# A change to a kernel

A Trainium2 kernel in Tile for eight cores. Each change is traced through the code before it is run; then its result is given, and at the end why.

## The inputs

From the reference program:

~~~python
D_MODEL = 1024
BATCH = 1
SEQ = 256
DEPTH = 1
MIX_WIDTH = D_MODEL
MOBA_HEAD_DIM = 64
MOBA_WIDTH = MIX_WIDTH // 2
MOBA_HEADS = MOBA_WIDTH // MOBA_HEAD_DIM
MOBA_BLOCK = 256
MOBA_TOPK = 3
MOBA_Q_CHUNK = 64
GDN_HEAD_DIM = 128
GDN_WIDTH = MIX_WIDTH - MOBA_WIDTH
GDN_HEADS = GDN_WIDTH // GDN_HEAD_DIM
GDN_CONV = 4
GDN_CHUNK = 64
N_GROUPS = 4
EXPERTS_PER_GROUP = 8
EXPERT_TOPK = 2
EXPERT_FF = D_MODEL // 4
RMS_EPS = 1e-6
IN_SPLITS = (MOBA_WIDTH, MOBA_WIDTH, MOBA_WIDTH, 3 * GDN_WIDTH, GDN_WIDTH, GDN_HEADS, GDN_HEADS)
IN_PROJ_WIDTH = 3 * MOBA_WIDTH + 4 * GDN_WIDTH + 2 * GDN_HEADS
kernel_name = 'hybrid_moba_gdn_hmoe'
_drawn_inputs = setup_float32
def setup_float32(seed: int = 0) -> dict:
    key = jax.random.key(0)
    ks = jax.random.split(key, 16)
    f32 = jnp.float32
    D = D_MODEL
    x = jax.random.normal(ks[0], (BATCH, SEQ, D), f32)
    attn_norm = 1.0 + 0.02 * jax.random.normal(ks[1], (DEPTH, D), f32)
    w_in = jax.random.normal(ks[2], (DEPTH, D, IN_PROJ_WIDTH), f32) * D ** -0.5
    conv_w = jax.random.normal(ks[3], (DEPTH, GDN_CONV, 3 * GDN_WIDTH), f32) * GDN_CONV ** -0.5
    A_log = jnp.log(jax.random.uniform(ks[4], (DEPTH, GDN_HEADS), f32, 1.0, 16.0))
    dt = jnp.exp(jax.random.uniform(ks[5], (DEPTH, GDN_HEADS), f32, np.log(1e-3), np.log(1e-1)))
    dt_bias = dt + jnp.log(-jnp.expm1(-dt))
    gdn_norm = 1.0 + 0.02 * jax.random.normal(ks[6], (DEPTH, GDN_HEAD_DIM), f32)
    w_out = jax.random.normal(ks[7], (DEPTH, MIX_WIDTH, D), f32) * MIX_WIDTH ** -0.5
    ffn_norm = 1.0 + 0.02 * jax.random.normal(ks[8], (DEPTH, D), f32)
    w_group = jax.random.normal(ks[9], (DEPTH, D, N_GROUPS), f32) * D ** -0.5
    w_router = jax.random.normal(ks[10], (DEPTH, D, N_GROUPS * EXPERTS_PER_GROUP), f32) * D ** -0.5
    w_gate = jax.random.normal(ks[11], (DEPTH, N_GROUPS, EXPERTS_PER_GROUP, D, EXPERT_FF), f32) * D ** -0.5
    w_up = jax.random.normal(ks[12], (DEPTH, N_GROUPS, EXPERTS_PER_GROUP, D, EXPERT_FF), f32) * D ** -0.5
    w_down = jax.random.normal(ks[13], (DEPTH, N_GROUPS, EXPERTS_PER_GROUP, EXPERT_FF, D), f32) * EXPERT_FF ** -0.5
    final_norm = 1.0 + 0.02 * jax.random.normal(ks[14], (D,), f32)
    return {'x': x, 'attn_norm': attn_norm, 'w_in': w_in, 'conv_w': conv_w, 'A_log': A_log,
            'dt_bias': dt_bias, 'gdn_norm': gdn_norm, 'w_out': w_out, 'ffn_norm': ffn_norm,
            'w_group': w_group, 'w_router': w_router, 'w_gate': w_gate, 'w_up': w_up,
            'w_down': w_down, 'final_norm': final_norm}
def setup_float32(seed=0):
    import zlib
    import numpy as np
    out = dict(_drawn_inputs(seed))
    spreads = {}
    factors = {'gdn_norm': 3.486, 'final_norm': 8.219, 'ffn_norm': 3.303}
    for name, (base, spread) in spreads.items():
        noise = np.random.default_rng([zlib.crc32(name.encode()), seed]).standard_normal(out[name].shape)
        drawn = base * np.exp(spread * noise) if base else spread * noise
        out[name] = __import__('jax').numpy.asarray(drawn.astype(out[name].dtype))
    for name, factor in factors.items():
        out[name] = (out[name] * factor).astype(out[name].dtype)
    return out
def setup_inputs():
    return {k: jnp.asarray(v).astype(jnp.bfloat16) for k, v in setup_float32(0).items()}
~~~

## The kernel

This version passes the check below. Parts that the changes do not touch are left out, as marked.

~~~python
import contextlib
import ml_dtypes
import numpy as np
import concourse.bass as bass
from concourse import mybir
F32 = mybir.dt.float32
BF = mybir.dt.bfloat16
FH = mybir.dt.float16
OP = mybir.AluOpType
AF = mybir.ActivationFunctionType
AX = mybir.AxisListType
ET = mybir.EngineType
GROUP = [list(range(8))]
NEG = -1.0e30
CAP = 32
EPS = 1e-6
OFF = 512.0
def input_shard_spec():
    return {
        "w_gate": (None, ("core_a", "core_b"), "hbm", None, None),
        "w_up": (None, ("core_a", "core_b"), "hbm", None, None),
        "w_down": (None, ("core_a", "core_b"), "hbm", None, None),
    }
# ... lines 24 to 35 left out
    for tt in range(2):
# ... lines 37 to 43 left out
def kernel(tc, ins, outs):
# ... lines 45 to 48 left out
    ctab = nc.inline_tensor(carr)
    def mm(o, l, r, start=True, stop=True, tp=None):
        t.matmul(o, lhsT=l, rhs=r, start=start, stop=stop, tile_position=tp)
    with tc.sbuf_pool(name="sb", bufs=1) as sb, contextlib.ExitStack() as es:
        def T(name, shape, dt=F32):
            return sb.tile(shape, dt, name=name)
        id_ = T("id_", [128, 128], BF)
        ident = id_[:]
        x_nat = T("x_nat", [128, 2, 1024], BF)
# ... lines 58 to 60 left out
        w_q = T("w_q", [128, 8, 128], BF)
        w_v = T("w_v", [128, 8, 128], BF)
        w_n = T("w_n", [128, 8, 128], BF)
        w_ab = T("w_ab", [128, 8, 2, 4], BF)
        w_a2 = T("w_a2", [128, 8, 2, 1], BF)
        w_m = T("w_m", [128, 8, 128], BF)
# ... lines 67 to 78 left out
        fnv = ins["final_norm"].rearrange("(q c) -> q c", q=4)
        def wload(eng, dst, off, n):
            eng.dma_start(out=dst, in_=w_in[:, :, bass.ds(off, n)])
        cvs = T("cvs", [4, 1536], BF)
        ones = T("ones", [128, 128], BF)
        ones32 = T("ones32", [128, 128])
        nhalf = T("nhalf", [128, 2])
        phalf = T("phalf", [128, 2])
        idz = T("idz", [128, 256])
        raws = {nm: T("raw_" + nm, [128, 260]) for nm in ("gk", "gq", "gv")}
        with tc.manual_schedule(engines={ET.SP, ET.Activation, ET.Pool, ET.DVE}):
            v.memset(ones[:], 1.0)
            v.memset(ones32[:], 1.0)
            v.memset(nhalf[:], -0.5)
            v.memset(phalf[:], 0.5)
# ... lines 94 to 111 left out
            head = pid_g // 2
            nc.gpsimd.dma_start(out=gnr[:], in_=ins["gdn_norm"][0:1, bass.ds((pid_g % 2) * 64, 64)].partition_broadcast(128))
            nc.gpsimd.dma_start(out=vec[8:16], in_=ins["ffn_norm"][0].rearrange("(k p) -> k p", p=128))
            wload(nc.sync, w_k[:], 2048 + h128, 128)
            wload(nc.sync, w_q[:], 1536 + h128, 128)
            wload(nc.sync, w_n[:, :, 64:128], 3072 + pid * 64, 64)
            wload(nc.sync, w_n[:, :, 0:64], 1024 + pid * 64, 64)
            nc.sync.dma_start(out=ct[:], in_=ctab[:, :])
            wload(nc.sync, w_v[:], 2560 + h128, 128)
            nc.sync.dma_start(out=wr[:, :, 0:4], in_=ins["w_group"][0].rearrange("(k p) c -> p k c", p=128))
            nc.sync.dma_start(out=wr[:, :, 4:36], in_=ins["w_router"][0].rearrange("(k p) c -> p k c", p=128))
            wload(nc.sync, w_m[:, :, 0:64], pid * 64, 64)
            wload(nc.sync, w_m[:, :, 64:128], 512 + pid * 64, 64)
            nc.sync.dma_start(out=w_row[0:64], in_=ins["w_out"][0][bass.ds(pid * 64, 64), :])
            nc.sync.dma_start(out=w_row[64:128], in_=ins["w_out"][0][bass.ds(512 + pid * 64, 64), :])
            nc.sync.dma_start(out=x_sl[:], in_=ins["x"][0].rearrange("(t p) d -> p t d", p=128)[:, :, bass.ds(pid * 128, 128)])
            for a in range(2):
                nc.sync.dma_start(out=w_o[64 * a : 64 * a + 64], in_=wov[a][:, :, bass.ds(pid * 128, 128)])
# ... lines 130 to 132 left out
            for e in range(3):
                nc.sync.dma_start(out=wd[:, e], in_=ins["w_down"][0, 0, e].rearrange("(k p) d -> p k d", p=128))
        def C(name, a=0, n=None):
            o, w = coff[name]
            return ct[:, o + a : o + (n if n is not None else w)]
        id32 = idz[:, 0:128]
        def pow_(o, i, e=nhalf):
            g.tensor_tensor(o, i, e[:, 0 : i.shape[1]], OP.pow)
        psA = tc.psum_pool(name="ps", bufs=1)
        es.enter_context(tc.manual_schedule(engines={ET.PE, ET.Activation, ET.DVE, ET.Pool}))
        with psA as ps:
            def P(name, shape=None, dt=F32, tag="b"):
                return ps.tile(shape or [128, 512], dt, name=name, tag=tag, bufs=5 if tag == "b" else 1)
            def warmup(n, name):
                p = P(name, tag="kk")
                for _ in range(n):
                    mm(p[:, 0:128], ones[:], ones[:])
            warm = T("warm", [128, 1])
            s.activation(warm[:], ones32[:, 0:1], AF.Tanh)
            warmup(22, "wu0")
            ssx = T("ssx", [128, 2])
            junk = T("junk", [128, 2, 1024], BF)
            s.activation(junk[:, 0], x_nat[:, 0], AF.Square, scale=1.0 / 32, accum_out=ssx[:, 0:1])
            v.scalar_tensor_tensor(junk[:, 1], x_nat[:, 1], 1.0 / 1024, x_nat[:, 1], OP.mult, OP.mult, accum_out=ssx[:, 1:2])
            xh = T("xh", [128, 8, 256], FH)
            pvec = P("pvec", [128, 64], BF, tag="h0")
            xTp = [P(f"xTp{i}", [128, 2, 256], BF) for i in range(4)]
            anf = T("anf", [128, 8])
            for tt in range(2):
                for k in range(8):
                    k = (0, 2, 1, 3, 4, 6, 5, 7)[k] if tt else k
                    t.transpose(xTp[k // 2][:, k % 2, tt * 128 : tt * 128 + 128], x_nat[:, tt, k * 128 : k * 128 + 128], ident)
                    if tt == 1 and k == 0:
                        t.transpose(pvec[:, 0:8], vec[0:8], id_[0:8, 0:8])
                        s.activation(anf[:], pvec[:, 0:8], AF.Copy)
            g.tensor_scalar(ssx[:], ssx[:], EPS, 0.0, OP.add, OP.add)
            g.tensor_copy(w_a2[:], w_ab[:, :, :, bass.ds(head, 1)])
            rx = T("rx", [128, 2])
            pow_(rx[:], ssx[:])
            hrx = T("hrx", [128, 2])
            g.tensor_scalar(hrx[:], rx[:], 0.5, 0.0, OP.mult, OP.add)
            rx8 = T("rx8", [128, 2])
            adf = T("adf", [128, 2, 1])
            id16 = T("id16", [128, 128], FH)
            v.tensor_copy(id32, ident)
            cv = T("cv", [4, 3, 128], BF)
            dr = T("dr", [128, 2, 128])
            def mkh(k):
                if (k // 2) % 2:
                    v.tensor_scalar(xh[:, k], xTp[k // 2][:, k % 2], anf[:, k : k + 1], None, OP.mult)
                else:
                    s.activation(xh[:, k], xTp[k // 2][:, k % 2], AF.Copy, scale=anf[:, k : k + 1])
            KO = (0, 2, 1, 3, 4, 6, 5, 7)
            for k in KO:
                mkh(k)
            for tt in range(2):
                g.tensor_scalar(dr[:, tt], id32, rx[:, tt : tt + 1], 0.0, OP.mult, OP.add)
            g.tensor_copy(cv[:], cvs[:].rearrange("p (i c) -> p i c", i=3)[:, :, bass.ds(head * 128, 128)])
            def projT(p, w, ks_=range(8)):
                for k in ks_:
                    if p is pgk:
                        k = KO[k]
                    mm(p[:, 0:256], w[:, k], xh[:, k], start=k == 0, stop=k == 7)
            RB = T("RB", [128, 256])
            pab = [P(f"pab{i}", tag=f"h{i}") for i in range(2)]
            pgk = P("pgk")
            def abp(k):
                k = KO[k]
                for tt in range(2):
                    mm(pab[tt][:, 0:2], xh[:, k, tt * 128 : tt * 128 + 128], w_a2[:, k, :, 0], start=k == 0, stop=k == 7)
            g.tensor_copy(adf[:], adr[:, :, bass.ds(head, 1)])
            g.tensor_copy(id16[:], ident)
            pdu = P("pdu", tag="kk")
            rbp = P("rbp", tag="kk")
            pvec2 = P("pvec2", [128, 64], BF)
            def dum(n):
                for _ in range(n):
                    mm(pdu[:, 0:256], ident, x_nat[:, 0, 0:256])
            dum(2)
            for k in range(8):
                projT(pgk, w_k, [k])
                if k < 3:
                    dum(1)
                if k >= 1:
                    abp(k - 1)
            abp(7)
            mm(rbp[:, 0:256], ones32[:], dr[:].rearrange("p a b -> p (a b)"))
            for i in range(3):
                t.transpose(pvec2[:, 4 * i : 4 * i + 4], cv[:, i], id_[0:4, 0:4])
            eA = T("eA", [128, 1])
            s.activation(eA[:], adf[:, 0], AF.Exp)
            s.activation(RB[:], rbp[:, 0:256], AF.Copy)
            vf = T("vf", [128, 16])
            s.activation(vf[:, 0:12], pvec2[:, 0:12], AF.Copy)
            cwf = vf[:, 0:12]
            fnt = T("fnt", [128, 16])
            fnf = fnt[:, 8:16]
            i8 = T("i8", [128, 128], BF)
            tk32 = T("tk32", [128, 128])
            mA = T("mA", [128, 2])
            g.tensor_scalar(mA[:], eA[:].to_broadcast([128, 2]), -1.0, 0.0, OP.mult, OP.add)
            pgq = P("pgq")
            projT(pgq, w_q)
            pgv = P("pgv")
            projT(pgv, w_v)
            tb = T("tb", [128, 2])
            gab = T("gab", [128, 2])
            gre = T("gre", [128, 2])
            gm = T("gm", [128, 2, 2])
            for tt in range(2):
                c = slice(tt, tt + 1)
                s.activation(gab[:, c], pab[tt][:, 0:1], AF.Abs, scale=rx[:, c], bias=adf[:, 1])
            s.activation(gm[:, 0], gab[:], AF.Exp, scale=-1.0)
            for tt in range(2):
                c = slice(tt, tt + 1)
                s.activation(gre[:, c], pab[tt][:, 0:1], AF.Relu, scale=rx[:, c], bias=adf[:, 1])
            s.activation(gm[:, 1], gre[:], AF.Exp, scale=mA[:, 0:1])
            for tt in range(2):
                c = slice(tt, tt + 1)
                s.activation(tb[:, c], pab[tt][:, 1:2], AF.Tanh, scale=hrx[:, c])
            dec = T("dec", [128, 2])
            g.tensor_scalar(dec[:], gm[:, 0], 1.0, 0.0, OP.add, OP.add)
            g.tensor_tensor(dec[:], dec[:], mA[:], OP.pow)
            dd = T("dd", [128, 2, 128])
            def mkdd():
                for tt in range(2):
                    v.tensor_scalar(dd[:, tt], id32, dec[:, tt : tt + 1], gm[:, 1, tt : tt + 1], OP.mult, OP.mult)
            bsel = T("bsel", [128, 2])
            g.tensor_scalar(bsel[:], tb[:], 1.0, 0.5, OP.add, OP.mult)
            acts = {}
            def tap(nm, i, j):
                rw = raws[nm]
                c = T("c_" + nm, [128, 256]) if j == 0 else acts["c" + nm]
                acts["c" + nm] = c
                w = cwf[:, 4 * i + j : 4 * i + j + 1]
                d = c if j == 0 else T(f"d{j}_" + nm, [128, 256])
                s.activation(d[:], rw[:, 1 + j : 257 + j], AF.Copy, scale=w)
                if j:
                    g.tensor_tensor(c[:], c[:], d[:], OP.add)
            HS = [slice(0, 128), slice(128, 256)]
            nk = T("nk", [128, 2])
            fk = T("fk", [128, 2])
            def tapv(nm, i, tt, j):
                if nm not in acts:
                    acts[nm] = [T("c_" + nm, [128, 256]), T("th_" + nm, [128, 256]), T("a_" + nm, [128, 256])]
                ck = acts[nm][0]
                o = tt * 128
                w = cwf[:, 4 * i + j : 4 * i + j + 1]
                src = raws[nm][:, 1 + j + o : 129 + j + o]
                if j == 0:
                    v.tensor_scalar(ck[:, HS[tt]], src, w, None, OP.mult)
                else:
                    v.scalar_tensor_tensor(ck[:, HS[tt]], src, w, ck[:, HS[tt]], OP.mult, OP.add)
            def rawv(nm, p, tt):
                v.tensor_tensor(raws[nm][:, 4 + tt * 128 : 132 + tt * 128], p[:, HS[tt]], RB[:, HS[tt]], OP.mult)
            def tanhv(nm, tt):
                s.activation(acts[nm][1][:, HS[tt]], acts[nm][0][:, HS[tt]], AF.Tanh, scale=0.5)
            def siluv(nm, tt):
                v.scalar_tensor_tensor(acts[nm][2][:, HS[tt]], acts[nm][1][:, HS[tt]], 1.0, acts[nm][0][:, HS[tt]], OP.add, OP.mult)
            kk = P("kk", tag="kk")
            kd = [kk[:, 0:128], kk[:, 128:256]]
            rg = P("rg")
            rg0 = P("rg0", tag="h0")
            zv = T("zv", [128, 2, 128])
            st = {"mv": zv}
            for tt in range(2):
                rawv("gk", pgk, tt)
            for j in range(4):
                for tt in range(2):
                    tapv("gk", 1, tt, j)
            ks = acts["gk"][2]
            for tt in range(2):
                tanhv("gk", tt)
            tq = T("tq", [128, 256])
            s.activation(tq[:], pgq[:, 0:256], AF.Copy)
            g.tensor_tensor(raws["gq"][:, 4:260], tq[:], RB[:], OP.mult)
            mkdd()
            for tt in range(2):
                siluv("gk", tt)
            mm(rg0[:, HS[0]], ones32[:], dd[:, 0])
            pnat = P("pnat")
            def pn(tt, ks_=range(8)):
                for k in ks_:
                    mm(pnat[:, HS[tt]], xh[:, k, HS[tt]], w_n[:, k, 0:128], start=k == 0, stop=k == 7)
            for tt in range(2):
                mm(kd[tt], ks[:, HS[tt]], ks[:, HS[tt]])
            mm(rg[:, HS[1]], ones32[:], dd[:, 1])
            early = {
                "Pa": lambda: pn(0, range(4)),
                "Pb": lambda: pn(0, range(4, 8)),
                "Pe": lambda: pn(1, range(4)),
                "Pf": lambda: pn(1, range(4, 8)),
                "Mz": lambda: projT(st["m"], w_m, range(4)),
                "T0": lambda: tap("gq", 0, 0),
                "T1": lambda: tap("gq", 0, 1),
                "T2": lambda: tap("gq", 0, 2),
                "T3": lambda: tap("gq", 0, 3),
                "M0": lambda: projT(st["m"], w_m, range(4, 6)),
                "M1": lambda: projT(st["m"], w_m, range(6, 8)),
            }
            SCHED = ["Pa Pb Pe Pf", "Mz M0 M1 T0 T1 T2 T3", "v0 c", "ff", "es q2 n128", "n32", "v10", "v11 wc0", "v12 v13", "m", "v2", "m2 sk nd1", "e01 s0", "s1", "s2 zv0 q3", "nd0 s3 v3", "k01 s4 nd", "k0 vt", "w0", "nn", "k1 zv1 z1 z2 k2", "", "k3 k4", "k5", "w1 pt", "w2 w3 pv", "", "wc2 xs"]
            for n in SCHED[0].split():
                early[n]()
            st["m"] = P("pm")
            E = T("E", [128, 384])
            Nh = [T(f"Nh{i}", [128, 128], FH) for i in range(2)]
# ... lines 339 to 362 left out
            N = T("N", [128, 128])
            Nn = T("Nn", [128, 128])
            Nd = T("Nd", [128, 2, 128])
            Ns = [T(f"Ns{i}", [128, 128], FH) for i in range(2)]
            Nl = [T(f"Nl{i}", [128, 128], FH) for i in range(2)]
            g16 = T("g16", [128, 128], FH)
            sk = T("sk", [128, 2])
            vn = T("vn", [128, 2, 128])
            PQ = T("PQ", [128, 384])
            eq = T("eq", [128, 2])
            nat = T("nat", [128, 2, 128])
            zg = T("zg", [128, 2, 64])
            qT = T("qT", [64, 256])
            kT = T("kT", [64, 256])
            def f_q2():
                c = acts["cgq"]
                th = T("th_gq", [128, 256])
                s.activation(th[:], c[:], AF.Tanh, scale=0.5)
                a = T("a_gq", [128, 256])
                g.tensor_tensor(th[:], th[:], c[:], OP.mult)
                g.tensor_tensor(a[:], th[:], c[:], OP.add)
                acts["gq"] = a
            def f_q3():
                qsq = T("qsq", [128, 256])
                s.activation(qsq[:], acts["gq"][:], AF.Square)
                st["qsq"] = qsq
            def f_v0():
                v.tensor_tensor(raws["gv"][:, 4:260], pgv[:, 0:256], RB[:], OP.mult)
            av = [T("c_gv", [128, 256]), T("th_gv", [128, 256]), T("a_gv", [128, 256])]
            def f_v1(j):
                w = cwf[:, 8 + j : 9 + j]
                src = raws["gv"][:, 1 + j : 257 + j]
                if j == 0:
                    s.activation(av[0][:], src, AF.Copy, scale=w)
                else:
                    v.scalar_tensor_tensor(av[0][:], src, w, av[0][:], OP.mult, OP.add)
            def f_v2():
                s.activation(av[1][:], av[0][:], AF.Tanh, scale=0.5)
            def f_v3():
                v.scalar_tensor_tensor(av[2][:], av[1][:], 1.0, av[0][:], OP.add, OP.mult)
            def f_zv(tt):
                return lambda: s.activation(zv[:, tt], pnat[:, HS[tt]], AF.Copy, scale=rx[:, tt : tt + 1])
            def f_es():
                g.tensor_tensor(Es[:, 0], E[:, 0:128], id32, OP.subtract)
                g.tensor_tensor(Es[:, 1], E[:, 256:384], id32, OP.subtract)
            def f_z1():
                zt = T("zt", [128, 2, 64])
                s.activation(zt[:], zv[:, :, 64:128], AF.Tanh, scale=0.5)
                gnf = T("gnf", [128, 64])
                g.tensor_scalar(gnf[:], gnr[:], 0.5, 0.0, OP.mult, OP.add)
                g.tensor_tensor(zg[:], zv[:, :, 64:128], gnf[:].unsqueeze(1).to_broadcast([128, 2, 64]), OP.mult)
                st["zt"] = zt
            def f_z2():
                v.scalar_tensor_tensor(zg[:], st["zt"][:], 1.0, zg[:], OP.add, OP.mult)
            def f_m():
                s.activation(qT[:], st["m"][0:64, 0:256], AF.Copy)
            def f_m2():
                v.tensor_tensor(kT[:], st["m"][64:128, 0:256], RB[64:128], OP.mult)
            def f_qk(b):
                def f():
                    qs = acts["gq"]
                    if b == 0:
                        st["qk"] = P("qk")
                    p = st["qk"]
                    if b < 3:
                        mm(p[:, b * 128 : b * 128 + 128], ks[:, (b // 2) * 128 : (b // 2) * 128 + 128], qs[:, ((b + 1) // 2) * 128 : ((b + 1) // 2) * 128 + 128])
                    else:
                        for tt in range(2):
                            mm(p[:, 384 + tt : 385 + tt], st["qsq"][:, tt * 128 : tt * 128 + 128], ones32[:, 0:1])
                return f
            def f_qk2():
                p = st["qk"]
                v.tensor_scalar(eq[:], p[:, 384:386], 128 * EPS / 4, 128 * EPS * EPS, OP.mult, OP.add)
                v.scalar_tensor_tensor(PQ[:, 0:256], p[:, 0:256], fk[:, 0:1], E[:, 0:256], OP.mult, OP.mult)
            def f_qk3():
                v.scalar_tensor_tensor(PQ[:, 256:384], st["qk"][:, 256:384], fk[:, 1:2], E[:, 256:384], OP.mult, OP.mult)
            def f_vt():
                vs = av[2]
                p = P("vtp")
                for tt in range(2):
                    t.transpose(p[:, tt * 128 : tt * 128 + 128], vs[:, tt * 128 : tt * 128 + 128], id32)
                for tt in range(2):
                    s.activation(vn[:, tt], p[:, tt * 128 : tt * 128 + 128], AF.Copy, scale=sk[:, tt : tt + 1])
            def f_sc(b):
                def f():
                    if b == 0:
                        st["sc"] = P("sc")
                    sc = st["sc"]
                    q, k = (b + 1) // 2, b // 2
                    o = sc[:, b * 128 : b * 128 + 128]
                    mm(o, qT[:, q * 128 : q * 128 + 128], kT[:, k * 128 : k * 128 + 128], stop=b == 1)
                    if b != 1:
                        mm(o, ident, C("causal"), start=False)
                return f
            def f_sc2():
                sc = st["sc"]
                mx = T("mx", [128, 2])
                v.tensor_reduce(mx[:, 0:1], sc[:, 0:128], AX.X, OP.max)
                v.tensor_reduce(mx[:, 1:2], sc[:, 128:384], AX.X, OP.max)
                nmx = T("nmx", [128, 2])
                v.scalar_tensor_tensor(nmx[:], mx[:], -0.125, rx[:], OP.mult, OP.mult)
                st["nmx"] = nmx
            def f_sc3():
                sc = st["sc"]
                nmx = st["nmx"]
# ... lines 468 to 473 left out
            def f_pt():
                ptp = P("ptp")
                for b in range(3):
                    t.transpose(ptp[:, b * 128 : b * 128 + 128], st["pe"][:, b * 128 : b * 128 + 128], id32)
                pT = T("pT", [128, 384])
                s.activation(pT[:], ptp[:, 0:384], AF.Copy)
                st["pT"] = pT
                v.reciprocal(st["rr"][:], st["rs"][:])
            def f_pv():
                pT, mv, rr = st["pT"], st["mv"], st["rr"]
                p = P("pam")
                mm(p[:, 0:64], pT[:, 0:128], mv[:, 0, 0:64])
                mm(p[:, 64:128], pT[:, 128:256], mv[:, 0, 0:64], stop=False)
                mm(p[:, 64:128], pT[:, 256:384], mv[:, 1, 0:64], start=False)
                for tt in range(2):
                    v.tensor_scalar(nat[:, tt, 0:64], p[:, tt * 64 : tt * 64 + 64], rr[:, tt : tt + 1], None, OP.mult)
# ... lines 490 to 494 left out
            def f_wc0():
                wrf = T("wrf", [128, 8, 36])
                g.tensor_tensor(wrf[:], wr[:], fnf.unsqueeze(2).to_broadcast([128, 8, 36]), OP.mult)
                g.tensor_copy(wrh, wrf[:])
                g.tensor_tensor(wrl, wrf[:], wrh, OP.subtract)
                g.tensor_copy(wsl[:].rearrange("p a b -> p (a b)").unsqueeze(1), wrw[:, bass.ds(pid_g, 1)])
            wrT = T("wrT", [128, 8, 128], BF)
            def f_wc1(a):
                def f():
                    p = P(f"wrp{a}", [128, 2, 128], BF)
                    for k in range(2):
                        t.transpose(p[:, k], w_row[:, (2 * a + k) * 128 : (2 * a + k) * 128 + 128], ident)
                    s.activation(wrT[:, 2 * a : 2 * a + 2], p[:], AF.Copy)
                return f
            def f_xs():
                p2 = P("xsp", [128, 1024], BF)
                for tt in range(2):
                    t.transpose(p2[:, tt * 128 : tt * 128 + 128], x_sl[:, tt], ident)
                s.activation(xsT[:], p2[:, 0:256], AF.Copy)
            def f_wc2():
                p = P("wcp")
                for k in range(8):
                    mm(p[:, 0:72], wrT[:, k], wrw[:, k], start=k == 0, stop=k == 7)
                v.tensor_reduce(Wc[:], p[:, 0:72].rearrange("p (a b) -> p b a", a=2), AX.X, OP.add)
            def f_nd():
                v.scalar_tensor_tensor(N[:], kk[:, 256:384], fk[:, 0:1], E[:, 128:256], OP.mult, OP.mult)
            def f_nn():
                p = P("nnp")
                t.transpose(p[:, 0:128], N[:], id32)
                s.activation(Nn[:], p[:, 0:128], AF.Copy)
            def f_nd2(i):
                def f():
                    v.scalar_tensor_tensor(Nd[:, i], kd[i], fk[:, i : i + 1], Es[:, i], OP.mult, OP.mult)
                    g.tensor_copy(Ns[i][:], Nd[:, i])
                    g.tensor_tensor(Nl[i][:], Nd[:, i], Ns[i][:], OP.subtract)
                return f
            def f_c():
                g.tensor_scalar(g16[:], ident, -1.0, 0.0, OP.mult, OP.add)
                g.tensor_scalar(rx8[:], rx[:], 0.125, 0.0, OP.mult, OP.add)
                g.tensor_scalar(i8[:], ident, 0.125, 0.0, OP.mult, OP.add)
                g.tensor_copy(tk32[:], C("tok4"))
            def f_sk():
                g.tensor_scalar(sk[:], nk[:], 1.0 / 16, 0.0, OP.mult, OP.add)
                pow_(sk[:], sk[:], phalf)
            def f_ff():
                p = P("pvec3", [128, 64], BF)
                t.transpose(p[:, 0:16], vec[:], id_[0:16, 0:16])
                s.activation(fnt[:], p[:, 0:16], AF.Copy)
            def f_n32():
                for i in range(2):
                    v.tensor_tensor(N32T[i], ntp[:, HS[i]], C("m32T"), OP.mult)
            def f_n128():
                for i in range(2):
                    v.tensor_tensor(N128T[i], ntp[:, HS[i]], C("m128T"), OP.mult)
            def f_e01():
                v.tensor_tensor_scan(E[:, 128:256], rg[:, 128:256], idz[:, 128:256], E[:, 127:128], OP.mult, OP.add)
            def f_k01():
                mm(kk[:, 256:384], ks[:, HS[0]], ks[:, HS[1]])
            items = {
                "v0": f_v0, "v10": lambda: f_v1(0), "v11": lambda: f_v1(1), "v12": lambda: f_v1(2), "v13": lambda: f_v1(3),
                "v2": f_v2, "v3": f_v3, "vt": f_vt, "sk": f_sk, "q2": f_q2, "q3": f_q3, "es": f_es, "n32": f_n32, "n128": f_n128,
                "ff": f_ff, "c": f_c, "m": f_m, "m2": f_m2, "nd0": f_nd2(0), "nd1": f_nd2(1), "zv0": f_zv(0), "zv1": f_zv(1),
                "s0": f_sc(0), "s1": f_sc(1), "s2": f_sc(2), "s3": f_sc2, "s4": f_sc3, "k01": f_k01, "e01": f_e01, "nd": f_nd, "nn": f_nn,
                "k0": f_qk(0), "k1": f_qk(1), "k2": f_qk(2), "k3": f_qk(3), "k4": f_qk2, "k5": f_qk3, "pt": f_pt, "z1": f_z1, "z2": f_z2,
                "w0": f_wc1(0), "w1": f_wc1(1), "w2": f_wc1(2), "w3": f_wc1(3), "xs": f_xs, "wc0": f_wc0, "wc2": f_wc2, "pv": f_pv,
            }
            fill = [[items[n] if n in items else early[n] for n in line.split()] for line in SCHED[2:]]
            def filler():
                if fill:
                    for f in fill.pop(0):
                        f()
# ... lines 566 to 596 left out
            for lv, NT in (("a", N32T), ("b", N128T)):
                M, Q = [0, 0], [0, 0]
# ... lines 599 to 618 left out
            R, Z = [0, 0], [0, 0]
# ... lines 620 to 653 left out
            TT = T("TT", [128, 128])
# ... lines 655 to 703 left out
            def dummy(n, name):
                p = P(name, tag="kk")
                for _ in range(n):
                    mm(p[:, 0:256], ident, xh[:, 0])
# ... lines 708 to 713 left out
            PAD = 16
# ... lines 715 to 741 left out
        with tc.psum_pool(name="pm", bufs=8) as pm:
            def PM(name, shape=None, dt=F32):
                return pm.tile(shape or [128, 512], dt, name=name, tag="m")
# ... lines 745 to 748 left out
            def resid(tt):
                for hf in range(2):
                    yp[tt][hf] = PM(f"yp{tt}{hf}")
                    mm(yp[tt][hf][:].rearrange("p (r c) -> p r c", r=4), i8[:], x2a[tt][:, hf * 4 : hf * 4 + 4], stop=False)
            resid(0)
            L = T("L", [128, 2, 36])
# ... lines 755 to 787 left out
            G = T("G", [128, 2, 4, CAP], BF)
            iob = iota[:].unsqueeze(1).to_broadcast([128, 8, CAP])
            def onehot(src):
                v.tensor_tensor(G[:].rearrange("p a e c -> p (a e) c"), iob, src.unsqueeze(2).to_broadcast([128, 8, CAP]), OP.is_equal)
            onehot(pp[:, 0:8])
# ... lines 793 to 799 left out
            def load_over(eng):
                nc.reg_load(oregs[eng], ovf[0:1, 0:1].bitcast(mybir.dt.int32))
# ... lines 802 to 811 left out
            def TS(name, *args):
                if name not in shared:
                    shared[name] = T(name, *args)
                return shared[name]
            def experts(tag, first):
# ... lines 817 to 859 left out
                W = TS("W", [128, 2, 4, CAP], BF)
                WT = TS("WT", [128, 2, 128], BF)
# ... lines 862 to 864 left out
                def chain(m):
                    v.scalar_tensor_tensor(th[:, HS[m]], th[:, HS[m]], 1.0, ph[m][:, 0:128], OP.add, OP.mult)
                    v.tensor_tensor(hid[:, HS[m]], th[:, HS[m]], ph[m][:, 128:256], OP.mult)
                pd = []
                def down(m, hf):
                    if m == 0:
                        pd.append(PM(f"pd{tag}{hf}"))
                    for e in range(4):
                        mm(pd[hf][32 * e : 32 * e + 32, :], hT[:, m, 32 * e : 32 * e + 32], wd[:, e, m, hf * 512 : hf * 512 + 512], start=m == 0, stop=m == 1, tp=(0, 32 * e))
# ... lines 874 to 954 left out
~~~

## The check

Each version is built for the chip and then run in the instruction-level simulator with its race detector on. The run must end, and the outputs must be finite and agree with the reference within bounds. A version can fail by a data race, a semaphore race, a deadlock, NaN or inf, wrong values, a read of memory that it has not written, or a refusal by the build. The simulator fills memory that was never written with NaN and refuses most reads of bytes that still belong to an earlier tile. Tile gives a tile its slot at its first write; tiles of one tag take their slots in the order in which the code first writes them, while other ready work may be reordered; a deadlock over slots is found when the kernel is built.

## Change 1, to the kernel above

~~~diff
--- before.py
+++ after.py
@@ -85,7 +85,7 @@
         nhalf = T("nhalf", [128, 2])
         phalf = T("phalf", [128, 2])
         idz = T("idz", [128, 256])
-        raws = {nm: T("raw_" + nm, [128, 260]) for nm in ("gk", "gq", "gv")}
+        raws = {nm: T("raw_" + nm, [128, 260], FH) for nm in ("gk", "gq", "gv")}
         with tc.manual_schedule(engines={ET.SP, ET.Activation, ET.Pool, ET.DVE}):
             v.memset(ones[:], 1.0)
             v.memset(ones32[:], 1.0)
@@ -114,14 +114,14 @@
             nc.gpsimd.dma_start(out=vec[8:16], in_=ins["ffn_norm"][0].rearrange("(k p) -> k p", p=128))
             wload(nc.sync, w_k[:], 2048 + h128, 128)
             wload(nc.sync, w_q[:], 1536 + h128, 128)
+            wload(nc.sync, w_v[:], 2560 + h128, 128)
             wload(nc.sync, w_n[:, :, 64:128], 3072 + pid * 64, 64)
             wload(nc.sync, w_n[:, :, 0:64], 1024 + pid * 64, 64)
             nc.sync.dma_start(out=ct[:], in_=ctab[:, :])
-            wload(nc.sync, w_v[:], 2560 + h128, 128)
+            wload(nc.sync, w_m[:, :, 0:64], pid * 64, 64)
+            wload(nc.sync, w_m[:, :, 64:128], 512 + pid * 64, 64)
             nc.sync.dma_start(out=wr[:, :, 0:4], in_=ins["w_group"][0].rearrange("(k p) c -> p k c", p=128))
             nc.sync.dma_start(out=wr[:, :, 4:36], in_=ins["w_router"][0].rearrange("(k p) c -> p k c", p=128))
-            wload(nc.sync, w_m[:, :, 0:64], pid * 64, 64)
-            wload(nc.sync, w_m[:, :, 64:128], 512 + pid * 64, 64)
             nc.sync.dma_start(out=w_row[0:64], in_=ins["w_out"][0][bass.ds(pid * 64, 64), :])
             nc.sync.dma_start(out=w_row[64:128], in_=ins["w_out"][0][bass.ds(512 + pid * 64, 64), :])
             nc.sync.dma_start(out=x_sl[:], in_=ins["x"][0].rearrange("(t p) d -> p t d", p=128)[:, :, bass.ds(pid * 128, 128)])
@@ -150,145 +150,131 @@
             warm = T("warm", [128, 1])
             s.activation(warm[:], ones32[:, 0:1], AF.Tanh)
             warmup(22, "wu0")
+            id16 = T("id16", [128, 128], FH)
+            g16 = T("g16", [128, 128], FH)
+            cv = T("cv", [4, 3, 128], BF)
+            g.tensor_copy(id32, ident)
+            g.tensor_copy(id16[:], ident)
+            g.tensor_scalar(g16[:], ident, -1.0, 0.0, OP.mult, OP.add)
+            g.tensor_copy(cv[:], cvs[:].rearrange("p (i c) -> p i c", i=3)[:, :, bass.ds(head * 128, 128)])
             ssx = T("ssx", [128, 2])
             junk = T("junk", [128, 2, 1024], BF)
-            s.activation(junk[:, 0], x_nat[:, 0], AF.Square, scale=1.0 / 32, accum_out=ssx[:, 0:1])
-            v.scalar_tensor_tensor(junk[:, 1], x_nat[:, 1], 1.0 / 1024, x_nat[:, 1], OP.mult, OP.mult, accum_out=ssx[:, 1:2])
+            v.scalar_tensor_tensor(junk[:, 0], x_nat[:, 0], 1.0 / 1024, x_nat[:, 0], OP.mult, OP.mult, accum_out=ssx[:, 0:1])
+            s.activation(junk[:, 1], x_nat[:, 1], AF.Square, scale=1.0 / 32, accum_out=ssx[:, 1:2])
             xh = T("xh", [128, 8, 256], FH)
             pvec = P("pvec", [128, 64], BF, tag="h0")
             xTp = [P(f"xTp{i}", [128, 2, 256], BF) for i in range(4)]
             anf = T("anf", [128, 8])
-            for tt in range(2):
-                for k in range(8):
-                    k = (0, 2, 1, 3, 4, 6, 5, 7)[k] if tt else k
+            vf = T("vf", [128, 12])
+            KO = (2, 0, 3, 1, 6, 4, 7, 5)
+            for tt in range(2):
+                for i in range(8):
+                    k = KO[i] if tt else i
                     t.transpose(xTp[k // 2][:, k % 2, tt * 128 : tt * 128 + 128], x_nat[:, tt, k * 128 : k * 128 + 128], ident)
-                    if tt == 1 and k == 0:
+                    if tt == 1 and i == 0:
                         t.transpose(pvec[:, 0:8], vec[0:8], id_[0:8, 0:8])
-                        s.activation(anf[:], pvec[:, 0:8], AF.Copy)
+                        v.tensor_copy(anf[:], pvec[:, 0:8])
+            for i in range(3):
+                t.transpose(pvec[:, 8 + 4 * i : 12 + 4 * i], cv[:, i], id_[0:4, 0:4])
+            rx = T("rx", [128, 2])
             g.tensor_scalar(ssx[:], ssx[:], EPS, 0.0, OP.add, OP.add)
+            pow_(rx[:], ssx[:])
             g.tensor_copy(w_a2[:], w_ab[:, :, :, bass.ds(head, 1)])
-            rx = T("rx", [128, 2])
-            pow_(rx[:], ssx[:])
-            hrx = T("hrx", [128, 2])
-            g.tensor_scalar(hrx[:], rx[:], 0.5, 0.0, OP.mult, OP.add)
             rx8 = T("rx8", [128, 2])
             adf = T("adf", [128, 2, 1])
-            id16 = T("id16", [128, 128], FH)
-            v.tensor_copy(id32, ident)
-            cv = T("cv", [4, 3, 128], BF)
             dr = T("dr", [128, 2, 128])
             def mkh(k):
                 if (k // 2) % 2:
                     v.tensor_scalar(xh[:, k], xTp[k // 2][:, k % 2], anf[:, k : k + 1], None, OP.mult)
                 else:
                     s.activation(xh[:, k], xTp[k // 2][:, k % 2], AF.Copy, scale=anf[:, k : k + 1])
-            KO = (0, 2, 1, 3, 4, 6, 5, 7)
             for k in KO:
                 mkh(k)
             for tt in range(2):
-                g.tensor_scalar(dr[:, tt], id32, rx[:, tt : tt + 1], 0.0, OP.mult, OP.add)
-            g.tensor_copy(cv[:], cvs[:].rearrange("p (i c) -> p i c", i=3)[:, :, bass.ds(head * 128, 128)])
+                v.tensor_scalar(dr[:, tt], id32, rx[:, tt : tt + 1], None, OP.mult)
+            DG = T("DG", [128, 12, 128], BF)
+            def mkdg(e, i):
+                e.tensor_tensor(DG[:, 4 * i : 4 * i + 4], ident.unsqueeze(1).to_broadcast([128, 4, 128]), vf[:, 4 * i : 4 * i + 4].unsqueeze(2).to_broadcast([128, 4, 128]), OP.mult)
+            v.tensor_copy(vf[:], pvec[:, 8:20])
+            mkdg(v, 1)
             def projT(p, w, ks_=range(8)):
-                for k in ks_:
-                    if p is pgk:
-                        k = KO[k]
-                    mm(p[:, 0:256], w[:, k], xh[:, k], start=k == 0, stop=k == 7)
+                for i in ks_:
+                    k = KO[i]
+                    mm(p[:, 0:256], w[:, k], xh[:, k], start=i == 0, stop=i == 7)
             RB = T("RB", [128, 256])
-            pab = [P(f"pab{i}", tag=f"h{i}") for i in range(2)]
+            pab = P("pab", tag="h1")
             pgk = P("pgk")
-            def abp(k):
-                k = KO[k]
-                for tt in range(2):
-                    mm(pab[tt][:, 0:2], xh[:, k, tt * 128 : tt * 128 + 128], w_a2[:, k, :, 0], start=k == 0, stop=k == 7)
             g.tensor_copy(adf[:], adr[:, :, bass.ds(head, 1)])
-            g.tensor_copy(id16[:], ident)
             pdu = P("pdu", tag="kk")
             rbp = P("rbp", tag="kk")
-            pvec2 = P("pvec2", [128, 64], BF)
             def dum(n):
                 for _ in range(n):
                     mm(pdu[:, 0:256], ident, x_nat[:, 0, 0:256])
+            HS = [slice(0, 128), slice(128, 256)]
             dum(2)
             for k in range(8):
                 projT(pgk, w_k, [k])
                 if k < 3:
                     dum(1)
-                if k >= 1:
-                    abp(k - 1)
-            abp(7)
-            mm(rbp[:, 0:256], ones32[:], dr[:].rearrange("p a b -> p (a b)"))
-            for i in range(3):
-                t.transpose(pvec2[:, 4 * i : 4 * i + 4], cv[:, i], id_[0:4, 0:4])
+            for tt in range(2):
+                mm(rbp[:, HS[tt]], ones32[:], dr[:, tt])
+            for tt in range(2):
+                for i in range(8):
+                    mm(pab[:, 2 * tt : 2 * tt + 2], xh[:, i, HS[tt]], w_a2[:, i, :, 0], start=i == 0, stop=i == 7)
             eA = T("eA", [128, 1])
+            for tt in range(2):
+                s.activation(RB[:, HS[tt]], rbp[:, HS[tt]], AF.Copy)
             s.activation(eA[:], adf[:, 0], AF.Exp)
-            s.activation(RB[:], rbp[:, 0:256], AF.Copy)
-            vf = T("vf", [128, 16])
-            s.activation(vf[:, 0:12], pvec2[:, 0:12], AF.Copy)
-            cwf = vf[:, 0:12]
             fnt = T("fnt", [128, 16])
             fnf = fnt[:, 8:16]
             i8 = T("i8", [128, 128], BF)
             tk32 = T("tk32", [128, 128])
             mA = T("mA", [128, 2])
             g.tensor_scalar(mA[:], eA[:].to_broadcast([128, 2]), -1.0, 0.0, OP.mult, OP.add)
+            nk = T("nk", [128, 2])
+            fk = T("fk", [128, 2])
+            def rawv(nm, p, c=slice(0, 256)):
+                v.tensor_tensor(raws[nm][:, 4 + c.start : 4 + c.stop], p[:, c], RB[:, c], OP.mult)
+            def conv(nm, i, p, c=slice(0, 256)):
+                for j in range(4):
+                    mm(p[:, 0 : c.stop - c.start], DG[:, 4 * i + j], raws[nm][:, 1 + j + c.start : 1 + j + c.stop], start=j == 0, stop=j == 3)
             pgq = P("pgq")
-            projT(pgq, w_q)
+            projT(pgq, w_q, range(3))
+            pck = [P(f"pck{i}") for i in range(2)]
+            thk = T("thk", [128, 256])
+            ks = T("a_gk", [128, 256])
+            for tt in range(2):
+                rawv("gk", pgk, HS[tt])
+            aa = T("aa", [128, 2, 2])
+            er = T("er", [128, 2, 2])
+            v.tensor_tensor(aa[:], pab[:, 0:4].rearrange("p (a b) -> p a b", a=2), rx[:].unsqueeze(2).to_broadcast([128, 2, 2]), OP.mult)
+            v.tensor_scalar(er[:, 1], aa[:, :, 0], adf[:, 1], 0.0, OP.add, OP.max)
+            v.scalar_tensor_tensor(er[:, 0], er[:, 1], -2.0, aa[:, :, 0], OP.mult, OP.add)
+            for tt in range(2):
+                conv("gk", 1, pck[tt], HS[tt])
+            projT(pgq, w_q, range(3, 8))
             pgv = P("pgv")
             projT(pgv, w_v)
             tb = T("tb", [128, 2])
-            gab = T("gab", [128, 2])
-            gre = T("gre", [128, 2])
             gm = T("gm", [128, 2, 2])
-            for tt in range(2):
-                c = slice(tt, tt + 1)
-                s.activation(gab[:, c], pab[tt][:, 0:1], AF.Abs, scale=rx[:, c], bias=adf[:, 1])
-            s.activation(gm[:, 0], gab[:], AF.Exp, scale=-1.0)
-            for tt in range(2):
-                c = slice(tt, tt + 1)
-                s.activation(gre[:, c], pab[tt][:, 0:1], AF.Relu, scale=rx[:, c], bias=adf[:, 1])
-            s.activation(gm[:, 1], gre[:], AF.Exp, scale=mA[:, 0:1])
-            for tt in range(2):
-                c = slice(tt, tt + 1)
-                s.activation(tb[:, c], pab[tt][:, 1:2], AF.Tanh, scale=hrx[:, c])
+            s.activation(gm[:, 0], er[:, 0], AF.Exp, bias=adf[:, 1])
+            for tt in range(2):
+                s.activation(thk[:, HS[tt]], pck[tt][:, 0:128], AF.Tanh, scale=0.5)
+                v.scalar_tensor_tensor(ks[:, HS[tt]], thk[:, HS[tt]], 1.0, pck[tt][:, 0:128], OP.add, OP.mult)
+            s.activation(gm[:, 1], er[:, 1], AF.Exp, scale=mA[:, 0:1])
+            s.activation(tb[:], aa[:, :, 1], AF.Tanh, scale=0.5)
             dec = T("dec", [128, 2])
             g.tensor_scalar(dec[:], gm[:, 0], 1.0, 0.0, OP.add, OP.add)
             g.tensor_tensor(dec[:], dec[:], mA[:], OP.pow)
+            mkdg(g, 0)
             dd = T("dd", [128, 2, 128])
-            def mkdd():
-                for tt in range(2):
-                    v.tensor_scalar(dd[:, tt], id32, dec[:, tt : tt + 1], gm[:, 1, tt : tt + 1], OP.mult, OP.mult)
+            rawv("gq", pgq)
+            for tt in range(2):
+                v.tensor_scalar(dd[:, tt], id32, dec[:, tt : tt + 1], gm[:, 1, tt : tt + 1], OP.mult, OP.mult)
+            rawv("gv", pgv)
             bsel = T("bsel", [128, 2])
             g.tensor_scalar(bsel[:], tb[:], 1.0, 0.5, OP.add, OP.mult)
-            acts = {}
-            def tap(nm, i, j):
-                rw = raws[nm]
-                c = T("c_" + nm, [128, 256]) if j == 0 else acts["c" + nm]
-                acts["c" + nm] = c
-                w = cwf[:, 4 * i + j : 4 * i + j + 1]
-                d = c if j == 0 else T(f"d{j}_" + nm, [128, 256])
-                s.activation(d[:], rw[:, 1 + j : 257 + j], AF.Copy, scale=w)
-                if j:
-                    g.tensor_tensor(c[:], c[:], d[:], OP.add)
-            HS = [slice(0, 128), slice(128, 256)]
-            nk = T("nk", [128, 2])
-            fk = T("fk", [128, 2])
-            def tapv(nm, i, tt, j):
-                if nm not in acts:
-                    acts[nm] = [T("c_" + nm, [128, 256]), T("th_" + nm, [128, 256]), T("a_" + nm, [128, 256])]
-                ck = acts[nm][0]
-                o = tt * 128
-                w = cwf[:, 4 * i + j : 4 * i + j + 1]
-                src = raws[nm][:, 1 + j + o : 129 + j + o]
-                if j == 0:
-                    v.tensor_scalar(ck[:, HS[tt]], src, w, None, OP.mult)
-                else:
-                    v.scalar_tensor_tensor(ck[:, HS[tt]], src, w, ck[:, HS[tt]], OP.mult, OP.add)
-            def rawv(nm, p, tt):
-                v.tensor_tensor(raws[nm][:, 4 + tt * 128 : 132 + tt * 128], p[:, HS[tt]], RB[:, HS[tt]], OP.mult)
-            def tanhv(nm, tt):
-                s.activation(acts[nm][1][:, HS[tt]], acts[nm][0][:, HS[tt]], AF.Tanh, scale=0.5)
-            def siluv(nm, tt):
-                v.scalar_tensor_tensor(acts[nm][2][:, HS[tt]], acts[nm][1][:, HS[tt]], 1.0, acts[nm][0][:, HS[tt]], OP.add, OP.mult)
+            mkdg(g, 2)
             kk = P("kk", tag="kk")
             kd = [kk[:, 0:128], kk[:, 128:256]]
             rg = P("rg")
@@ -296,41 +282,26 @@
             zv = T("zv", [128, 2, 128])
             st = {"mv": zv}
             for tt in range(2):
-                rawv("gk", pgk, tt)
-            for j in range(4):
-                for tt in range(2):
-                    tapv("gk", 1, tt, j)
-            ks = acts["gk"][2]
-            for tt in range(2):
-                tanhv("gk", tt)
-            tq = T("tq", [128, 256])
-            s.activation(tq[:], pgq[:, 0:256], AF.Copy)
-            g.tensor_tensor(raws["gq"][:, 4:260], tq[:], RB[:], OP.mult)
-            mkdd()
-            for tt in range(2):
-                siluv("gk", tt)
+                mm(kd[tt], ks[:, HS[tt]], ks[:, HS[tt]])
             mm(rg0[:, HS[0]], ones32[:], dd[:, 0])
+            mm(rg[:, HS[1]], ones32[:], dd[:, 1])
+            pcq = P("pcq")
+            conv("gq", 0, pcq)
             pnat = P("pnat")
             def pn(tt, ks_=range(8)):
                 for k in ks_:
                     mm(pnat[:, HS[tt]], xh[:, k, HS[tt]], w_n[:, k, 0:128], start=k == 0, stop=k == 7)
-            for tt in range(2):
-                mm(kd[tt], ks[:, HS[tt]], ks[:, HS[tt]])
-            mm(rg[:, HS[1]], ones32[:], dd[:, 1])
             early = {
                 "Pa": lambda: pn(0, range(4)),
                 "Pb": lambda: pn(0, range(4, 8)),
                 "Pe": lambda: pn(1, range(4)),
                 "Pf": lambda: pn(1, range(4, 8)),
                 "Mz": lambda: projT(st["m"], w_m, range(4)),
-                "T0": lambda: tap("gq", 0, 0),
-                "T1": lambda: tap("gq", 0, 1),
-                "T2": lambda: tap("gq", 0, 2),
-                "T3": lambda: tap("gq", 0, 3),
+                "e01": lambda: v.tensor_tensor_scan(E[:, 128:256], rg[:, 128:256], idz[:, 128:256], E[:, 127:128], OP.mult, OP.add),
                 "M0": lambda: projT(st["m"], w_m, range(4, 6)),
                 "M1": lambda: projT(st["m"], w_m, range(6, 8)),
             }
-            SCHED = ["Pa Pb Pe Pf", "Mz M0 M1 T0 T1 T2 T3", "v0 c", "ff", "es q2 n128", "n32", "v10", "v11 wc0", "v12 v13", "m", "v2", "m2 sk nd1", "e01 s0", "s1", "s2 zv0 q3", "nd0 s3 v3", "k01 s4 nd", "k0 vt", "w0", "nn", "k1 zv1 z1 z2 k2", "", "k3 k4", "k5", "w1 pt", "w2 w3 pv", "", "wc2 xs"]
+            SCHED = ["Pa Pb Pe Pf", "e01 Mz M0 M1", "c", "ff", "es q2 n128", "n32", "cv", "wc0 q3", "v2 m", "m2", "sk nd1", "s0 s1 s2", "zv0", "nd0 s3", "s4 nd k01", "k0 vt", "k1 nn", "zv1 z1", "z2 k2", "k3 k4", "k5", "w0", "w1 pt", "w2", "pv w3", "", "wc2 xs", "", ""]
             for n in SCHED[0].split():
                 early[n]()
             st["m"] = P("pm")
@@ -365,7 +336,6 @@
             Nd = T("Nd", [128, 2, 128])
             Ns = [T(f"Ns{i}", [128, 128], FH) for i in range(2)]
             Nl = [T(f"Nl{i}", [128, 128], FH) for i in range(2)]
-            g16 = T("g16", [128, 128], FH)
             sk = T("sk", [128, 2])
             vn = T("vn", [128, 2, 128])
             PQ = T("PQ", [128, 384])
@@ -374,32 +344,23 @@
             zg = T("zg", [128, 2, 64])
             qT = T("qT", [64, 256])
             kT = T("kT", [64, 256])
+            qs = T("a_gq", [128, 256])
+            vs = T("a_gv", [128, 256])
             def f_q2():
-                c = acts["cgq"]
                 th = T("th_gq", [128, 256])
-                s.activation(th[:], c[:], AF.Tanh, scale=0.5)
-                a = T("a_gq", [128, 256])
-                g.tensor_tensor(th[:], th[:], c[:], OP.mult)
-                g.tensor_tensor(a[:], th[:], c[:], OP.add)
-                acts["gq"] = a
+                s.activation(th[:], pcq[:, 0:256], AF.Tanh, scale=0.5)
+                v.scalar_tensor_tensor(qs[:], th[:], 1.0, pcq[:, 0:256], OP.add, OP.mult)
             def f_q3():
                 qsq = T("qsq", [128, 256])
-                s.activation(qsq[:], acts["gq"][:], AF.Square)
+                s.activation(qsq[:], qs[:], AF.Square)
                 st["qsq"] = qsq
-            def f_v0():
-                v.tensor_tensor(raws["gv"][:, 4:260], pgv[:, 0:256], RB[:], OP.mult)
-            av = [T("c_gv", [128, 256]), T("th_gv", [128, 256]), T("a_gv", [128, 256])]
-            def f_v1(j):
-                w = cwf[:, 8 + j : 9 + j]
-                src = raws["gv"][:, 1 + j : 257 + j]
-                if j == 0:
-                    s.activation(av[0][:], src, AF.Copy, scale=w)
-                else:
-                    v.scalar_tensor_tensor(av[0][:], src, w, av[0][:], OP.mult, OP.add)
+            def f_cv():
+                st["cv"] = P("pcv")
+                conv("gv", 2, st["cv"])
             def f_v2():
-                s.activation(av[1][:], av[0][:], AF.Tanh, scale=0.5)
-            def f_v3():
-                v.scalar_tensor_tensor(av[2][:], av[1][:], 1.0, av[0][:], OP.add, OP.mult)
+                th = T("th_gv", [128, 256])
+                s.activation(th[:], st["cv"][:, 0:256], AF.Tanh, scale=0.5)
+                v.scalar_tensor_tensor(vs[:], th[:], 1.0, st["cv"][:, 0:256], OP.add, OP.mult)
             def f_zv(tt):
                 return lambda: s.activation(zv[:, tt], pnat[:, HS[tt]], AF.Copy, scale=rx[:, tt : tt + 1])
             def f_es():
@@ -420,7 +381,6 @@
                 v.tensor_tensor(kT[:], st["m"][64:128, 0:256], RB[64:128], OP.mult)
             def f_qk(b):
                 def f():
-                    qs = acts["gq"]
                     if b == 0:
                         st["qk"] = P("qk")
                     p = st["qk"]
@@ -437,7 +397,6 @@
             def f_qk3():
                 v.scalar_tensor_tensor(PQ[:, 256:384], st["qk"][:, 256:384], fk[:, 1:2], E[:, 256:384], OP.mult, OP.mult)
             def f_vt():
-                vs = av[2]
                 p = P("vtp")
                 for tt in range(2):
                     t.transpose(p[:, tt * 128 : tt * 128 + 128], vs[:, tt * 128 : tt * 128 + 128], id32)
@@ -529,7 +488,6 @@
                     g.tensor_tensor(Nl[i][:], Nd[:, i], Ns[i][:], OP.subtract)
                 return f
             def f_c():
-                g.tensor_scalar(g16[:], ident, -1.0, 0.0, OP.mult, OP.add)
                 g.tensor_scalar(rx8[:], rx[:], 0.125, 0.0, OP.mult, OP.add)
                 g.tensor_scalar(i8[:], ident, 0.125, 0.0, OP.mult, OP.add)
                 g.tensor_copy(tk32[:], C("tok4"))
@@ -546,15 +504,12 @@
             def f_n128():
                 for i in range(2):
                     v.tensor_tensor(N128T[i], ntp[:, HS[i]], C("m128T"), OP.mult)
-            def f_e01():
-                v.tensor_tensor_scan(E[:, 128:256], rg[:, 128:256], idz[:, 128:256], E[:, 127:128], OP.mult, OP.add)
             def f_k01():
                 mm(kk[:, 256:384], ks[:, HS[0]], ks[:, HS[1]])
             items = {
-                "v0": f_v0, "v10": lambda: f_v1(0), "v11": lambda: f_v1(1), "v12": lambda: f_v1(2), "v13": lambda: f_v1(3),
-                "v2": f_v2, "v3": f_v3, "vt": f_vt, "sk": f_sk, "q2": f_q2, "q3": f_q3, "es": f_es, "n32": f_n32, "n128": f_n128,
+                "cv": f_cv, "v2": f_v2, "vt": f_vt, "sk": f_sk, "q2": f_q2, "q3": f_q3, "es": f_es, "n32": f_n32, "n128": f_n128,
                 "ff": f_ff, "c": f_c, "m": f_m, "m2": f_m2, "nd0": f_nd2(0), "nd1": f_nd2(1), "zv0": f_zv(0), "zv1": f_zv(1),
-                "s0": f_sc(0), "s1": f_sc(1), "s2": f_sc(2), "s3": f_sc2, "s4": f_sc3, "k01": f_k01, "e01": f_e01, "nd": f_nd, "nn": f_nn,
+                "s0": f_sc(0), "s1": f_sc(1), "s2": f_sc(2), "s3": f_sc2, "s4": f_sc3, "k01": f_k01, "nd": f_nd, "nn": f_nn,
                 "k0": f_qk(0), "k1": f_qk(1), "k2": f_qk(2), "k3": f_qk(3), "k4": f_qk2, "k5": f_qk3, "pt": f_pt, "z1": f_z1, "z2": f_z2,
                 "w0": f_wc1(0), "w1": f_wc1(1), "w2": f_wc1(2), "w3": f_wc1(3), "xs": f_xs, "wc0": f_wc0, "wc2": f_wc2, "pv": f_pv,
             }
~~~

### Trace

1. The diff, in order.
 - `raws` tiles become FH, [128,260].
 - The `w_v` and `w_m` loads move up on the sync queue.
 - `id32`, `id16`, `g16` and `cv` are now made on Pool before the statistics; the two square sums swap engines.
 - `pvec` (tag h0) also takes the conv weights in columns 8:20, and `pvec2` is gone. `KO` changes and `dr` moves to DVE.
 - `DG` [128,12,128] BF is new. `projT` sets start and stop by position.
 - `pab` becomes one h1 tile. `rbp` is written in two halves.
 - The conv taps become matmuls into `pck0`, `pck1`, `pcq` and `pcv` (tag b). Gate math uses `aa` and `er`.
 - `tap`, `tapv`, `acts`, `f_v0`, `f_v1` and `f_v3` go; `f_cv` arrives and `f_q2`/`f_v2` change.
 - `e01` becomes an early item, and `SCHED` is rewritten.

2. `DG` and `conv`. `conv` reads `raws[nm][:, 1 + j + c.start : 1 + j + c.stop]`. For c = 0:128 this is columns 1:129 (j=0) to 4:132 (j=3); for c = 128:256 it is 129:257 to 132:260. `rawv` writes 4:132 and 132:260. Columns 1:4 are padding, whose fill is in left-out lines 94 to 111. The writer of `DG` rows 4:8 is `mkdg(v, 1)`, after `v.tensor_copy(vf[:], pvec[:, 8:20])`. Rows 0:4 come from `mkdg(g, 0)` before `conv("gq", 0, pcq)`, and rows 8:12 from `mkdg(g, 2)` before `cv`. BF lhsT with FH rhs is the pairing that `w[:, k]` with `xh[:, k]` already runs. The start and stop flags at j=0 and j=3 make one four-step group per tile.

3. `pvec`. Transposes write columns 0:8, then 8:12, 12:16 and 16:20, each an even run at a 4-byte boundary, so the bf16 pairing rule on the Trainium skill's PSUM page is met. `v.tensor_copy(anf[:], pvec[:, 0:8])` precedes the later transposes in the code, and Tile serializes same-bank accesses of two engines. Is DVE legal here? It reads one PSUM operand and writes SBUF.

4. `projT` with `KO = (2,0,3,1,6,4,7,5)`. i=0 gives k=2 with start, a middle trip i=4 gives k=6 with neither flag, i=7 gives k=5 with stop. `pgq` is split as range(3) and range(3, 8), with `conv` between them in other banks. For `pm`, range(4), range(4,6) and range(6,8) cover all eight positions. Each group stays whole.

5. `pab` holds two groups in one bank: tt=0 runs i=0..7 to its end before the start at tt=1. The Trainium skill (PSUM) says a starting matmul clears bits, not data, so columns 0:2 keep their finished sums. `rbp` follows the same reasoning.

6. Gate math. `er[:, 1]` = max(z, 0) with z = a·rx + bias; `er[:, 0]` = −2·max(z,0) + a·rx; adding the bias in the Exp gives z − 2max(z,0) = −|z|, the old `gab` value negated. `tb` is Tanh(0.5·b·rx), as with `hrx`. `aa[:, :, 0]` and `er[:, 1]` are both [128,2], so shapes agree.

7. Tag b has five slots. First writes of the printed tiles run xTp0..3, pgk, pgq, pck0, pck1, pgv, rg, pcq, pnat, pm.
 - pgq, pck0, pck1 and pgv can follow the four xTp tiles, whose readers are the `mkh` calls.
 - rg can follow pgk, freed by `rawv("gk", ...)`.
 - pcq and pnat follow pck0, pck1, pgq or pgv, all read earlier on DVE and ACT without needing pcq.

 At pm the live set among these tiles is rg, pcq, pnat, pm. Later, `pcq` lasts until `q2` while `rg` ends at `e01`; before, `rg` lasted and `pgv` ended at `v0`. The count does not grow there. `pcv` comes after `q2` and is released at `v2`. No cycle shows in the printed lines.

8. Tags h0, h1 and kk have one slot each. h0: pvec, then rg0, after the `vf` copy. kk: wu0, pdu, rbp, then `kk`, after the `RB` copies. The writes to `kk` so far are `kd[0]` (columns 0:128) and `kd[1]` (128:256).

9. `e01` in `early` reads `E[:, 127:128]` and `rg[:, 128:256]`. `rg` is written by `mm(rg[:, HS[1]], ...)`. The scan that writes `E[:, 0:128]`, and the place where `SCHED[1]` is run, lie in left-out lines 339 to 362, so nothing is concluded there. The lambda finds `E` when called.

10. Now `SCHED` against its producers. `q3` follows `q2`; `v2` follows `cv`; `m2` follows `m`; `sk` precedes `vt`; `s0 s1 s2` follow `m2`; `k0` follows `q2`; `k2` follows `k1`; `k3` follows `q3`; `z1` follows `zv0` and `zv1`; `nn` follows `nd`.

11. One line remains: the old `"k01 s4 nd"` is now `"s4 nd k01"`. `fill` keeps the order of `line.split()`, and `filler` calls `for f in fill.pop(0): f()`, so `f_nd` is emitted before `f_k01`. `f_nd` does `v.scalar_tensor_tensor(N[:], kk[:, 256:384], fk[:, 0:1], E[:, 128:256], ...)`. Who writes `kk[:, 256:384]` before that?

12. The only printed writer is `f_k01`: `mm(kk[:, 256:384], ks[:, HS[0]], ks[:, HS[1]])`. `kd` covers 0:256 only. Could Tile put the matmul first? Dependencies follow the code order, so the later matmul is a write after a read and waits for `f_nd`. Bytes: `f_nd` reads byte offsets 1024 to 1536 of the kk bank. The earlier kk tenants wrote `p[:, 0:128]` (wu0), `pdu[:, 0:256]` and `rbp[:, HS[tt]]`, all within 0 to 1024. So this range was never written by any printed line, in this tile or an earlier one.

13. What follows: `N` would take those bytes, then `nnp` and `Nn` would carry them into the off-diagonal solve. The read itself is met first, on every schedule, since DVE order is the code order and no earlier writer exists.

14. Weighing: the conv matmuls, slot counts and gate algebra close. The swapped `nd` and `k01` is certain on every schedule; its unwritten PSUM columns are NaN in the simulator. The fault is best named as a read of never-written memory; a NaN report is the second wording. Forecast: the run is expected to stop at `f_nd`'s read of `kk[:, 256:384]`.

Verdict before the run: it reads memory that it has not written, or goes out of bounds (chance of passing: 4 in 100).

### Result

The version read memory that it had not written, or went out of bounds.

~~~text
concourse.bass_interp.WorkerFailure: Worker process crashed during simulation: 1 (exit code 1), 2 (exit code 1), 3 (exit code 1), 4 (exit code 1), 5 (exit code 1), 6 (exit code 1), 7 (exit code 1), 8 (exit code 1)
Worker 1 raised RuntimeError: Attempt to read data for psum tensor kk_378 (id: 15) accessed memory that's uninitialized
(The other workers' errors are in this exception's `raised`, and on stderr.)
~~~

## Why change 1 failed

Another version passed the same check. Against the failing version:

~~~diff
--- before.py
+++ after.py
@@ -301,7 +301,7 @@
                 "M0": lambda: projT(st["m"], w_m, range(4, 6)),
                 "M1": lambda: projT(st["m"], w_m, range(6, 8)),
             }
-            SCHED = ["Pa Pb Pe Pf", "e01 Mz M0 M1", "c", "ff", "es q2 n128", "n32", "cv", "wc0 q3", "v2 m", "m2", "sk nd1", "s0 s1 s2", "zv0", "nd0 s3", "s4 nd k01", "k0 vt", "k1 nn", "zv1 z1", "z2 k2", "k3 k4", "k5", "w0", "w1 pt", "w2", "pv w3", "", "wc2 xs", "", ""]
+            SCHED = ["Pa Pb Pe Pf", "e01 Mz M0 M1", "c", "ff", "es q2 n128", "n32", "cv", "wc0 q3", "v2 m", "m2", "sk nd1", "s0 s1 s2", "zv0", "nd0 s3", "s4 k01 nd", "k0 vt", "k1 nn", "zv1 z1", "z2 k2", "k3 k4", "k5", "w0", "w1 pt", "w2", "pv w3", "", "wc2 xs", "", ""]
             for n in SCHED[0].split():
                 early[n]()
             st["m"] = P("pm")
~~~

`f_nd` runs `v.scalar_tensor_tensor(N[:], kk[:, 256:384], fk[:, 0:1], ...)`, and the only printed writer of those columns is `f_k01`: `mm(kk[:, 256:384], ks[:, HS[0]], ks[:, HS[1]])`. The changed line `"s4 nd k01"` makes `filler` emit the read first, since it calls the items in the order of `line.split()`. Dependencies follow that order, so the matmul becomes a write that must wait for the read; nothing can move it ahead. The reads and writes are ordered, so no race arises: the bytes are simply empty.

Columns 256:384 of float32 are bytes 1024 to 1536 of the bank. The two `kd` products cover columns 0:256, and the earlier tiles of tag `kk` (`wu0`, `pdu`, `rbp`) also stay within columns 0:256. The message names `kk_378` as uninitialized, which fits; it does not name the instruction, but the repair only puts `k01` ahead of `nd` and passes, so the reader is `f_nd`.

The passing kernel had `"k01 s4 nd"`. The repair's `"s4 k01 nd"` restores producer before consumer and cures the fault. The rule comes from the code order and the check's ban on reading unwritten memory. A chip would be harmed too (not run): the Trainium skill's PSUM page says nothing resets PSUM data within a process, so `N` would be built from leftovers (zeros if this is the first kernel of a fresh process).

The trace in hindsight. The forecast was right. Steps 11 and 12 decided it: the reordered `"s4 nd k01"`, and the recount that no printed line writes columns 256:384 of `kk` before `f_nd`. The numbers hold on recount: 256 × 4 = 1024 and 384 × 4 = 1536. Step 2 left the padding fill, and step 9 the scan and the place that runs `SCHED[1]`, to left-out lines; step 7 could judge slots only from printed tiles. The failing run alone does not settle these; the version that differs only in `"s4 k01 nd"` passed, which closes them for the simulator. The trace named no second fault.

To carry over. When a change reorders a list of emitted work items, check for each moved item that the item writing its operands, here `k01` for `nd`, still comes earlier: Tile orders accesses to the same bytes by the code's order and cannot put a later write of them before a read.
